# A change to a kernel

A Trainium2 kernel in raw Bass. Each change is traced through the code before it is run; then its result is given, and at the end why.

## The inputs

From the reference program:

~~~python
D_MODEL = 2048
BATCH = 1
SEQ = 256
DEPTH = 1
HEAD_DIM = 128
LRU_BLOCKS = 6
LRU_BD = 128
LRU_W = LRU_BLOCKS * LRU_BD
LRU_C = 8.0
CONV_W = 4
SWA_HEADS = 6
SWA_W = SWA_HEADS * HEAD_DIM
DILATED_PATTERNS = ((128, 1), (512, 4), (2048, 16))
SB_HEADS = 4
SB_W = SB_HEADS * HEAD_DIM
MIX_W = LRU_W + SWA_W + SB_W
IN_W = 2 * LRU_W + 3 * SWA_W + 3 * SB_W
Q_BLOCK = 128
REL_BUCKETS = 32
REL_MAX_DIST = 2048
PEER_HEADS = 8
PEER_NKEYS = 128
PEER_EXPERTS = PEER_NKEYS * PEER_NKEYS
PEER_DQ = 256
PEER_TOPK = 16
TOK_BLOCK = 128
NEG_INF = -1e30
EPS = 1e-6
kernel_name = "hybrid_lru_dilated_stickbreak_peer_block"
_drawn_inputs = setup_inputs
def setup_inputs(seed: int = 0) -> dict:
    key = jax.random.key(seed)
    ks = jax.random.split(key, 24)
    D = D_MODEL
    f32 = jnp.float32
    def nrm(k, shape, s):
        return jax.random.normal(k, shape, f32) * s
    u = jax.random.uniform(ks[13], (DEPTH, LRU_W), f32, minval=0.9, maxval=0.999)
    sig = u ** (1.0 / LRU_C)
    lam = jnp.log(sig) - jnp.log1p(-sig)
    return {
        "x": nrm(ks[0], (BATCH, SEQ, D), 1.0),
        "c": nrm(ks[1], (BATCH, D), 1.0),
        "w_mod": nrm(ks[2], (DEPTH, D, 6 * D), 0.5 * D ** -0.5),
        "b_mod": nrm(ks[3], (DEPTH, 6 * D), 0.02),
        "norm_mix": 1.0 + nrm(ks[4], (DEPTH, D), 0.02),
        "norm_ffn": 1.0 + nrm(ks[5], (DEPTH, D), 0.02),
        "w_in": nrm(ks[6], (DEPTH, D, IN_W), D ** -0.5),
        "conv_w": nrm(ks[7], (DEPTH, CONV_W, LRU_W), CONV_W ** -0.5),
        "conv_b": nrm(ks[8], (DEPTH, LRU_W), 0.02),
        "lru_w_rec": nrm(ks[9], (DEPTH, LRU_BLOCKS, LRU_BD, LRU_BD), LRU_BD ** -0.5),
        "lru_b_rec": nrm(ks[10], (DEPTH, LRU_W), 0.02),
        "lru_w_in": nrm(ks[11], (DEPTH, LRU_BLOCKS, LRU_BD, LRU_BD), LRU_BD ** -0.5),
        "lru_b_in": nrm(ks[12], (DEPTH, LRU_W), 0.02),
        "lru_lambda": lam,
        "rel_bias": nrm(ks[14], (REL_BUCKETS, SWA_HEADS), 0.1),
        "gnorm_lru": 1.0 + nrm(ks[15], (DEPTH, LRU_W), 0.02),
        "gnorm_swa": 1.0 + nrm(ks[16], (DEPTH, SWA_W), 0.02),
        "gnorm_sb": 1.0 + nrm(ks[17], (DEPTH, SB_W), 0.02),
        "w_out": nrm(ks[18], (DEPTH, MIX_W, D), MIX_W ** -0.5),
        "peer_wq": nrm(ks[19], (DEPTH, D, PEER_HEADS * PEER_DQ), D ** -0.5),
        "peer_subkeys": nrm(ks[20], (DEPTH, PEER_HEADS, 2, PEER_NKEYS, PEER_DQ // 2), (PEER_DQ // 2) ** -0.5),
        "peer_u": nrm(ks[21], (DEPTH, PEER_EXPERTS, D), D ** -0.5),
        "peer_v": nrm(ks[22], (DEPTH, PEER_EXPERTS, D), 1.0),
        "final_norm": 1.0 + nrm(ks[23], (D,), 0.02),
    }
def setup_inputs(seed=0):
    import zlib
    import numpy as np
    out = dict(_drawn_inputs(seed))
    spreads = {}
    factors = {'norm_mix': 3.73,
     'conv_b': 2.819,
     'lru_b_rec': 31.574,
     'lru_b_in': 24.613,
     'rel_bias': 3.337,
     'gnorm_lru': 96.27,
     'gnorm_swa': 99.625,
     'gnorm_sb': 124.255,
     'final_norm': 23.201,
     'norm_ffn': 18.718}
    for name, (base, spread) in spreads.items():
        noise = np.random.default_rng([zlib.crc32(name.encode()), seed]).standard_normal(out[name].shape)
        drawn = base * np.exp(spread * noise) if base else spread * noise
        out[name] = jnp.asarray(drawn.astype(out[name].dtype))
    for name, factor in factors.items():
        out[name] = (out[name] * factor).astype(out[name].dtype)
    return out
~~~

## The kernel

This version passes the check below. Parts that the changes do not touch are left out, as marked.

~~~python
from contextlib import ExitStack
import concourse.bass as bass
import numpy as np
from concourse import mybir
P = 128
F32 = mybir.dt.float32
F32R = mybir.dt.float32r
I32 = mybir.dt.int32
U32 = mybir.dt.uint32
ALU = mybir.AluOpType
ACT = mybir.ActivationFunctionType
AX = mybir.AxisListType
T = 256
TT = T // P
D = 2048
KD = D // P
EPS = 1e-6
LRU_N, SWA_H, SB_H = 6, 6, 4
CONV_W = 4
LRU_C = 8.0
HEAD_SCALE = 128.0 ** -0.5
PATTERNS = ((128, 1), (512, 4), (2048, 16))
BUCKETS, MAX_DIST = 32, 2048
NEG_INF = -1e30
TAKEN = -3.0e38
PEER_H, TOPK = 8, 16
HC = 2 * PEER_H
NB = 128
XA, QC, KC, VC, QB, KB, VB, GA, NZ = 0, 6, 10, 14, 18, 24, 30, 36, 42
N_OUT = NZ
N_WQ = N_OUT + KD
N_U = N_WQ + KD
W_RING = 4
# ... lines 34 to 37 left out
M_ALL = M_G2 + KD
M_RING = 2
M_RING0 = 4
GB = 2
FIRST = 12
EARLY = 20
LAG = 24
NV = NB // GB
assert LAG % (4 * GB) == 0
TAILS = LAG // GB // 4
V_TAIL = NV - 4 * TAILS + 2
GT = 4
TQ = 4
TW = T // TQ
SPREADS = T // GT
HOT_RING = 4
PAR = {}
# ... lines 55 to 60 left out
N_PAR = _at
CST = {"ident": (0, P), "iota": (P, P)}
N_CST = 2 * P
MIX = {"after": (0, P), "strict": (P, T), "bar": (P + T, T), "times": (P + 2 * T, T)}
N_MIX = P + 3 * T
N_SHIFT = T + P
class Steps:
    def __init__(self, engine, sem):
        self.engine, self.sem, self.n = engine, sem, 0
    def did(self, ins):
        ins.then_inc(self.sem, 1)
        self.n += 1
        return self.n
    def settle(self, n=None):
        self.engine.wait_ge(self.sem, self.n if n is None else n)
def hybrid_block(nc, xT, par, cst, mixc, shifts, relb, wmod, wst, lruw, subk, vtab, rel_dram, gates_dram, res_dram, out):
    ctx = ExitStack()
    with ctx:
        def sem(name):
            return ctx.enter_context(nc.semaphore(name))
        base = (nc.sbuf_base + 31) // 32 * 32
        size = (nc.sbuf_usable_end - base) // 4 - 8
        ctx.enter_context(nc.sbuf_tensor("slab", [P, size], F32))
        def at(name, kb, shape, dt=F32):
            assert kb * 256 + int(np.prod(shape)) <= size, name
            return nc.alloc_sbuf_tensor_at(name, [P, *shape], dt, offset=base + int(kb * 1024))
        par_sb = at("par_sb", 0, [N_PAR])
        cst_sb = at("cst_sb", 1, [N_CST])
        ones = at("ones", 2, [P])
        small = at("small", 2.5, [256])
        modv = at("modv", 3.5, [6, KD])
        coef = at("coef", 4, [2, KD])
        ms = at("ms", 4.25, [3, T])
        rstd = at("rstd", 7.25, [3, T])
        picks = at("picks", 10.25, [3, T])
        wraw = at("wraw", 13.5, [W_RING, KD, P])
        wlo = at("wlo", 13.5, [W_RING, KD, P], F32R)
        hid = at("hid", 45.5, [KD, T])
        h_lo = at("h_lo", 45.5, [KD, T], F32R)
        h32 = at("h32", 157.5, [KD, T])
        x0 = at("x0", 157.5, [KD, T])
        squares0 = at("squares0", 61.5, [KD, T])
        mod_ring0 = at("mod_ring0", 77.5, [M_RING0, D])
        relw = at("relw", 109.5, [SWA_H, P])
        rel_rows = at("rel_rows", 112.5, [SWA_H, N_SHIFT])
        shifts_sb = at("shifts_sb", 127.5, [N_SHIFT])
        relb_sb = at("relb_sb", 130, [SWA_H])
        z = at("z", 61.5, [GA, T])
        cx = at("cx", 97.5, [LRU_N, T])
        rg = at("rg", 103.5, [LRU_N, T])
        ig = at("ig", 109.5, [LRU_N, T])
        th = at("th", 115.5, [LRU_N, T])
        vs = at("vs", 121.5, [TT, SWA_H + SB_H, P])
        relbias = at("relbias", 131.5, [SWA_H, T])
        mix_sb = at("mix_sb", 145.5, [N_MIX])
        mod_ring = at("mod_ring", 173.5, [M_RING, D])
        mod_acc = [at("mod_acc0", 137.5, [D]), at("mod_acc1", 205.5, [D])]
        lw = at("lw", 213.5, [2, LRU_N, P])
        zs0, zs1 = at("zs0", 97.5, [SB_H, T]), at("zs1", 101.5, [SB_H, P])
        e0, e1 = at("e0", 103.5, [SB_H, T]), at("e1", 107.5, [SB_H, P])
        sp0, sp1 = at("sp0", 109.5, [SB_H, T]), at("sp1", 113.5, [SB_H, P])
        yc = at("yc", 61.5 + QC, [SB_H, T])
        l1 = at("l1", 97.5, [SWA_H, T])
        l0 = at("l0", 109.5, [SWA_H, P])
        pt0 = at("pt0", 61.5 + QB, [SWA_H, T])
        pt1 = at("pt1", 61.5 + KB, [SWA_H, P])
        squares1 = at("squares1", 97.5, [KD, T])
        sq_ring = at("sq_ring", 61.5, [4, T])
        res = at("res", 189.5, [KD, T])
        h_hi = at("h_hi", 61.5, [KD, T], F32R)
        qry = at("qry", 213.5, [4, T])
        eqs = at("eqs", 205.5, [PEER_H, T])
        k = 77.5
        score = at("score", k, [TT, HC, P]); k += 16
        left = at("left", k, [TT, HC, P]); k += 16
        cand = at("cand", k, [PEER_H, T]); k += 8
        cleft = at("cleft", k, [PEER_H, T]); k += 8
        subk_sb = at("subk_sb", k, [HC, P]); k += 8
        top_v = at("top_v", k, [TT, HC, TOPK]); k += 2
        top_i = at("top_i", k, [TT, HC, TOPK], U32); k += 2
        top_f = at("top_f", k, [TT, HC, TOPK]); k += 2
        best_i = at("best_i", k, [PEER_H, TOPK], I32); k += 0.5
        half_i = at("half_i", k, [PEER_H, TOPK], I32); k += 0.5
        half_f = at("half_f", k, [PEER_H, TOPK]); k += 0.5
        pick_t = at("pick_t", k, [TT, 3, PEER_H, TOPK]); k += 3
        assert k <= 157.5
        gstage = at("gstage", 85.5, [2, NB, TW])
        hot_a = at("hot_a", 173.5, [HOT_RING, GT, P])
        hot_b = at("hot_b", 181.5, [HOT_RING, GT, P])
        whi = at("whi", 77.5, [W_RING, KD, P], F32R)
        vraw = at("vraw", 109.5, [2 * GB, D])
        vlo = at("vlo", 109.5, [2 * GB, D], F32R)
# ... lines 153 to 158 left out
        phi = at("phi", 189.5, [2, GB, T], F32R)
        act_u = at("act_u", 193.5, [LAG, T])
        y0 = at("y0", 141.5, [D])
        res2 = at("res2", 109.5, [KD, T])
        squares3 = at("squares3", 61.5, [KD, T])
        ps = ctx.enter_context(nc.psum_tensor("ps", [P, 8, 512], F32))
        def banks(b, *shape):
            n = int(np.prod(shape))
            flat = ps[:, b:b + (n + 511) // 512, :].rearrange("p a b -> p (a b)")[:, 0:n]
            names = "abcd"[:len(shape)]
            if len(shape) == 1:
                return flat
            return flat.rearrange(f"p ({' '.join(names)}) -> p {' '.join(names)}",
                                  **{names[i]: shape[i] for i in range(1, len(shape))})
        ps_w = [banks(0, T), banks(1, T)]
        ps_modcol = banks(7, 3, KD)
        ps_gates = banks(2, 2, LRU_N, T)
        ps_vt = [banks(2, 4, P), banks(3, 4, P), banks(4, 4, P)]
        ps_bz0, ps_bz1 = banks(4, SB_H, T), banks(6, SB_H, P)
        ps_bo = banks(2, SB_H, T)
        ps_l1, ps_l0 = banks(5, SWA_H, T), banks(3, SWA_H, P)
        ps_pt0, ps_pt1 = banks(3, SWA_H, P), banks(5, 2, SWA_H, P)
        ps_so = banks(2, SWA_H, T)
        ps_ssq = [banks(5, 2, T)[:, 0], banks(5, 2, T)[:, 1], banks(6, T)]
        ps_sc = [banks(2 + i, TT, P) for i in range(4)]
        ps_spread = [banks(4 + i, GT, P) for i in range(HOT_RING)]
        ps_y0 = [banks(2 + i, 512) for i in range(4)]
        ps_y1 = [banks(6, 512), banks(7, 512)]
        def pcol(name, i=0, n=None):
            a, w = PAR[name]
            return par_sb[:, a + i:a + i + (w - i if n is None else n)]
        def mixcol(name, i=0):
            a, w = MIX[name]
            return mix_sb[:, a + i:a + w]
        ident, iota = cst_sb[:, 0:P], cst_sb[:, P:2 * P]
        csil = small[:, 0:KD]
# ... lines 195 to 197 left out
        stat = small[:, 112:112 + 4 * 8]
        def tile_of(tensor, i):
            return tensor[:, bass.ds(i, 1)].rearrange("p o t -> p (o t)")
        s_par, s_cst, s_x, s_rel, s_lruw, s_subk = (sem(n) for n in (
            "par_loaded", "cst_loaded", "x_loaded", "rel_loaded", "lru_weights_loaded", "subkeys_loaded"))
# ... lines 203 to 216 left out
        s_modacc, s_modcol, s_modread = sem("mod_tiles_added"), sem("mod_columns"), sem("mod_columns_read")
        s_wmm, s_wev = sem("chunk_products"), sem("chunks_evacuated")
        s_conv, s_gate, s_sig, s_a = sem("conv_done"), sem("gates_in_psum"), sem("sigmoids"), sem("a_and_tanh")
        s_var, s_sqrt, s_gelu = sem("lru_scale_squared"), sem("lru_scale"), sem("gate_branch_done")
        s_vt, s_vev = sem("v_transposed"), sem("v_evacuated")
        s_sl, s_slr, s_sm, s_se, s_sp = (sem("swa_logits"), sem("swa_logits_read"), sem("swa_shifted"),
                                         sem("swa_exp"), sem("swa_probs"))
        s_spt, s_spe, s_so = sem("swa_probs_transposed"), sem("swa_probsT_ready"), sem("swa_out")
        s_bz, s_bzr, s_bln, s_bsp = sem("sb_scores"), sem("sb_scores_read"), sem("sb_log"), sem("sb_softplus")
        s_baf, s_bx, s_bex, s_bp, s_bo = (sem("sb_after"), sem("sb_exponent"), sem("sb_expd"), sem("sb_weights"),
                                          sem("sb_out"))
        s_ya, s_yb, s_yc, s_y = sem("ya_ready"), sem("yb_ready"), sem("yc_ready"), sem("y_normed")
        s_sqk = sem("x1_tiles_squared")
        s_sc, s_scr = sem("peer_scores"), sem("peer_scores_read")
        s_gx, s_ge, s_pk, s_pkt, s_pkr = (sem("gate_shifted"), sem("gate_exp"), sem("picks_ready"),
                                          sem("picks_transposed"), sem("picks_read"))
        s_hot, s_gmm, s_gev = sem("one_hots"), sem("gates_spread"), sem("gates_staged")
        s_gst = [sem(f"gates_stored{q}") for q in range(TQ)]
        s_hhi, s_h1, s_h2 = sem("h_hi_tiles"), sem("h1_tiles"), sem("h2_tiles")
        s_whi, s_wlo, s_vhi, s_vlo = sem("w_hi_ready"), sem("w_lo_ready"), sem("v_hi_ready"), sem("v_lo_ready")
        s_pm, s_phi, s_plo = sem("weights_ready"), sem("weights_hi_ready"), sem("weights_lo_ready")
        s_y0mm, s_vmm, s_yadd = sem("y0_group_products"), sem("y1_products"), sem("y1_added")
        s_y0e, s_yt, s_x2, s_o, s_st = (sem("y0_evacuated"), sem("y_transposed"), sem("x2_tiles"), sem("out_tiles"),
                                        sem("out_stored"))
        block = ctx.enter_context(nc.Block())
        def stretch(engine, n0, n1, body, per=4):
            if n1 - n0 >= 2 * per:
                assert (n1 - n0) % per == 0
                with engine.Fori(0, (n1 - n0) // per) as i:
                    for j in range(per):
                        body((n0 + j) % per, i * per + (n0 + j), i, n0 + j)
            else:
                for n in range(n0, n1):
                    body(n % per, n, 0, n)
        def turns(i, n, ring, per=4):
            return i * (per // ring) + (n // ring + 1)
        @block.sync
        def _(sp):
            sp.dma_start(par_sb[:], par).then_inc(s_par, 16)
            sp.dma_start(x0[:], xT).then_inc(s_x, 16)
            def load_mod0(slot, n):
                sp.dma_start(mod_ring0[:, slot], wmod[bass.ds(n, 1)].rearrange("o p n -> (o p) n")).then_inc(s_m0[slot], 16)
            def load_w(slot, n):
                sp.dma_start(wraw[:, slot], wst[bass.ds(n, 1)].rearrange("o p k c -> (o p) k c")).then_inc(s_w[slot], 16)
# ... lines 261 to 266 left out
            def next_mod0(j, n, i, k):
                sp.wait_ge(s_modacc, n - M_RING0 + 1)
                load_mod0(j, n)
# ... lines 270 to 272 left out
            def load_mod(j, n, i, k):
                if not (isinstance(n, int) and n < M_G1 + M_RING):
                    sp.wait_ge(s_modacc, n - M_RING + 1)
                sp.dma_start(mod_ring[:, k % 2], wmod[bass.ds(n, 1)].rearrange("o p n -> (o p) n")).then_inc(s_m[k % 2], 16)
            for n in range(M_G1, M_G1 + 4):
                load_mod(0, n, 0, n)
            stretch(sp, M_G1 + 4, M_C2 + 8, load_mod)
            sp.wait_ge(s_wmm, NZ)
            sp.dma_start(res[:], xT).then_inc(s_x, 16)
            stretch(sp, M_C2 + 8, M_G2 + 8, load_mod)
            sp.dma_start(subk_sb[:], subk).then_inc(s_subk, 16)
            sp.wait_ge(s_wev, N_WQ)
            sp.dma_start(res_dram, res[:]).then_inc(s_spill, 16)
            stretch(sp, M_G2 + 8, M_ALL, load_mod)
            def load_v(j, n):
                sp.dma_start(vraw[:, j], vtab[bass.ds(n, 1)].rearrange("o p d -> (o p) d")).then_inc(s_v[j], 16)
            def load_g(half, n):
                sp.dma_start(gring[:, half].rearrange("p q b t -> p q (b t)"),
                             gates_dram[:, :, bass.ds(n * GB, GB), :].rearrange("q a b t -> a q (b t)")).then_inc(s_g[half], 16)
            lead = LAG + W_RING
            for g in range(2):
                for n in range(N_U + LAG + g * GB, N_U + LAG + (g + 1) * GB):
                    sp.wait_ge(s_wmm, n - W_RING + 1)
                    load_w(n % W_RING, n)
                if g == 0:
# ... lines 298 to 302 left out
            def next_group(half, n):
                sp.wait_ge(s_pm, n - 1)
                load_g(half, n)
                sp.wait_ge(s_vmm, n * 4 - 4)
                for j in range(GB):
                    load_v(half * GB + j, n * GB + j)
            with sp.Fori(0, (NB - lead) // 4) as i:
                for g in range(2):
                    for j in range(GB):
                        n = N_U + lead + g * GB + j
                        sp.wait_ge(s_wmm, i * 4 + (n - W_RING + 1))
                        load_w(n % W_RING, i * 4 + n)
                    next_group(g, i * 2 + (2 + g))
            def load_tail(slot, n):
                sp.dma_start(wraw[:, slot].rearrange("p k c -> p (k c)"),
                             vtab[bass.ds(n, 1)].rearrange("o p d -> (o p) d")).then_inc(s_w[slot], 16)
            for g in range(2):
                for j in range(GB):
                    m = N_U + NB + g * GB + j
                    sp.wait_ge(s_wmm, m - W_RING + 1)
                    load_tail(m % W_RING, (V_TAIL + g) * GB + j)
                next_group(g, V_TAIL - 2 + g)
# ... lines 325 to 331 left out
                        load_v(g * GB + j, i * (4 * GB) + ((n + 4) * GB + j))
                for g in range(2):
                    n = V_TAIL + g
                    sp.wait_ge(s_pm, i * 4 + (n + 1))
                    load_g(g, i * 4 + (n + 2))
                    sp.wait_ge(s_vmm, i * 16 + (n + 1) * 4)
                    for j in range(GB):
                        load_tail((N_U + NB + g * GB + j) % W_RING, i * (4 * GB) + ((n + 4) * GB + j))
            for g in range(2):
                sp.wait_ge(s_pm, NV - 3 + g)
                load_g(g, NV - 2 + g)
        @block.tensor
        def _(pe):
            mm = nc.tensor.matmul
            flip = nc.tensor.transpose
            def three(dst, hi, lo, src_hi, src_lo, first, last):
                mm(dst, hi, src_hi, start=first, stop=False)
                mm(dst, hi, src_lo, start=False, stop=False)
                return mm(dst, lo, src_hi, start=False, stop=last)
            def chunk(j, n, i, k, src=hid, evac=True, between=None, tiles=None):
                if evac:
                    pe.wait_ge(s_wev, n - 1)
                pe.wait_ge(s_w[j], turns(i, k, W_RING) * 16)
                for kk in range(KD):
                    if tiles:
                        pe.wait_ge(tiles[0], kk + 1)
                    r = mm(ps_w[k % 2], wraw[:, j, kk, :], src[:, kk, :], start=(kk == 0), stop=(kk == KD - 1))
                    if kk == KD - 1:
                        r.then_inc(s_wmm, 1)
                    if between:
                        between(kk)
            def sum_squares(dst, sq, tiles):
                for i, kk in enumerate(tiles):
                    r = mm(dst, ones[:], sq[:, kk, :], start=(i == 0), stop=(i == len(tiles) - 1))
                r.then_inc(s_ssq, 1)
            pe.wait_ge(s_ones, 1)
            pe.wait_ge(s_sq, 1)
            sum_squares(banks(7, T), squares0, range(KD))
            pe.wait_ge(s_relw, 1)
            for h in range(SWA_H):
                r = mm(ps[:, h, 0:N_SHIFT], relw[0:BUCKETS, h, :], shifts_sb[0:BUCKETS, :], start=True, stop=True)
            r.then_inc(s_relps, 1)
            def mod_columns(col, acc, by_quarters=False):
                for kk in range(KD):
                    if by_quarters and kk % 4 == 0:
                        pe.wait_ge(*((s_modlast, kk // 4 + 1) if kk // 4 < 3 else (s_modacc, M_G1)))
                    r = mm(ps_modcol[:, col, kk:kk + 1], mod_acc[acc][:, kk * P:(kk + 1) * P], ones[:, 0:1],
                           start=True, stop=True)
                r.then_inc(s_modcol, 1)
            pe.wait_ge(s_ms, 1)
# ... lines 382 to 396 left out
            stretch(pe, 10, 18, chunk)
            def turn_values(first, rounds):
                for g, (z0, h0) in enumerate(rounds):
                    for i in range(4):
                        tt, h = first[g][i]
                        r = flip(ps_vt[g][:, i, :], z[:, z0 + h, tt * P:(tt + 1) * P], ident)
                    r.then_inc(s_vt, 1)
            pe.wait_ge(s_sig, 2)
            pe.wait_ge(s_wev, 18)
            for h in range(SB_H):
                mm(ps_bz0[:, h, :], z[:, KC + h, 0:P], z[:, QC + h, :], start=True, stop=True)
# ... lines 408 to 428 left out
            r.then_inc(s_bo, 1)
            pe.wait_ge(s_wev, 30)
            pe.wait_ge(s_bx, 2)
            pe.wait_ge(s_modread, 2)
# ... lines 433 to 439 left out
            stretch(pe, 30, 36, chunk)
            pe.wait_ge(s_wev, 36)
            pe.wait_ge(s_slr, 2)
            turn_values([[(0, h) for h in range(4)], [(0, 4), (0, 5), (1, 0), (1, 1)], [(1, h) for h in range(2, 6)]],
# ... lines 444 to 467 left out
            sum_squares(ps_ssq[1], squares1, range(6, 12))
            def x1_square(tile, n, first=False, last=False):
                pe.wait_ge(s_sqk, n)
                r = mm(ps_ssq[2], ones[:], sq_ring[:, tile % 4, :], start=first, stop=last, skip_group_check=True)
                return r
            def out_chunk(j, n, i, k):
                chunk(j, n, i, k, tiles=(s_y,) if k == N_OUT else None)
                if k > N_OUT:
                    r = x1_square((k - N_OUT - 1) % 4, n - N_OUT, first=(k == N_OUT + 1 and isinstance(n, int)))
                    r.then_inc(s_ssq, 1)
# ... lines 478 to 481 left out
            for n in range(N_OUT + 12, N_WQ):
# ... lines 483 to 485 left out
                out_chunk(n % 4, n, 0, n)
            x1_square(3, KD, last=True).then_inc(s_ssq, 1)
            pe.wait_ge(s_subk, 16)
            def scores(hc):
                pe.wait_ge(s_wev, N_WQ + hc + 1)
                if hc >= 4:
                    pe.wait_ge(s_scr, hc - 3)
                for tt in range(TT):
                    r = mm(ps_sc[hc % 4][:, tt, :], qry[:, hc % 4, tt * P:(tt + 1) * P], subk_sb[:, hc, :],
                           start=True, stop=True)
                r.then_inc(s_sc, 1)
# ... lines 497 to 500 left out
            def h2_chunk(j, n, i, k):
                chunk(j, n, i, k, src=h32)
# ... lines 503 to 514 left out
            pe.wait_ge(s_pkr, 2)
            def spread(r_, n, first=False):
                pe.wait_ge(s_hot, n + 1)
                if not first:
                    pe.wait_ge(s_gev, n - (HOT_RING - 1))
                for t in range(GT):
                    r = mm(ps_spread[r_][:, t, :], hot_a[:, r_, t, :], hot_b[:, r_, t, :], start=True, stop=True)
                r.then_inc(s_gmm, 1)
            per = SPREADS // (EARLY - FIRST)
            pe.wait_ge(s_modread, 5)
            def chunk_and_spreads(j, n, i, k):
                def between(kk):
                    if (kk + 1) % (KD // per) == 0:
                        m = (k - N_U - FIRST) * per + kk // (KD // per)
                        spread(m % HOT_RING, i * (4 * per) + m, first=(m < HOT_RING and isinstance(n, int)))
                chunk(j, n, i, k, src=h32, between=between)
            for n in range(N_U + FIRST, N_U + FIRST + 4):
                chunk_and_spreads(n % 4, n, 0, n)
            stretch(pe, N_U + FIRST + 4, N_U + EARLY, chunk_and_spreads)
            def u_block(j, n, i, k):
                if k == N_U + EARLY:
                    pe.wait_ge(s_h, KD)
                pe.wait_ge(s_wlo, n - (N_U + EARLY - 1))
                pe.wait_ge(s_wev, n - 1)
                for kk in range(KD):
                    r = three(ps_w[k % 2], whi[:, j, kk, :], wlo[:, j, kk, :], h_hi[:, kk, :], h_lo[:, kk, :],
                              kk == 0, kk == KD - 1)
                r.then_inc(s_wmm, 1)
            for n in range(N_U + EARLY, N_U + LAG):
                u_block(n % 4, n, 0, n)
            v_ring = [(vhi[b], vlo[:, b]) for b in range(2 * GB)]
            w_ring = [tuple(w[:, (N_U + NB + b) % W_RING].rearrange("p k c -> p (k c)") for w in (whi, wlo))
                      for b in range(W_RING)]
            def v_group(half_, n, split, blocks, first=False, last=False):
                pe.wait_ge(s_plo, n + 1)
                for j in range(GB):
                    pe.wait_ge(split[0], split[1] + (j + 1))
                    wh, wl = phi[:, half_, j, 0:P], plo[:, half_, j, 0:P]
                    for u in range(4):
                        vh, vl = (v[:, u * 512:(u + 1) * 512] for v in blocks[j])
                        mm(ps_y0[u], wh, vh, start=(first and j == 0), stop=False, skip_group_check=True)
                        mm(ps_y0[u], wh, vl, start=False, stop=False, skip_group_check=True)
                        r = mm(ps_y0[u], wl, vh, start=False, stop=(last and j == GB - 1), skip_group_check=True)
                if last:
                    r.then_inc(s_y0mm, 1)
                for u in range(4):
                    if not (first and u < 2):
                        pe.wait_ge(s_yadd, n * 4 + (u - 1))
                    for j in range(GB):
                        wh, wl = phi[:, half_, j, P:T], plo[:, half_, j, P:T]
                        vh, vl = (v[:, u * 512:(u + 1) * 512] for v in blocks[j])
                        mm(ps_y1[u % 2], wh, vh, start=(j == 0), stop=False)
                        mm(ps_y1[u % 2], wh, vl, start=False, stop=False)
                        r = mm(ps_y1[u % 2], wl, vh, start=False, stop=(j == GB - 1))
                    r.then_inc(s_vmm, 1)
            def from_v(g, n, m, **kw):
                v_group(g, n, (s_vlo, m * GB), v_ring[g * GB:g * GB + GB], **kw)
            def from_w(g, n, m, **kw):
                v_group(g, n, (s_wlo, m - (N_U + EARLY)), w_ring[g * GB:g * GB + GB], **kw)
# ... lines 574 to 579 left out
            with pe.Fori(1, loops) as i:
                for g in range(2):
# ... lines 582 to 584 left out
                    from_v(g, i * 2 + g, i * 2 + g)
            def turn(i, last=False):
                for g in range(2):
                    from_v(g, i * 4 + (V_TAIL - 2 + g), i * 2 + (V_TAIL - 2 + g))
                for g in range(2):
                    from_w(g, i * 4 + (V_TAIL + g), i * (2 * GB) + (N_U + NB + g * GB), last=(last and g == 1))
# ... lines 591 to 595 left out
            for kk in range(KD):
                if kk >= 4:
                    pe.wait_ge(s_x2, kk - 3)
                flip(banks(kk % 4, TT, P)[:, 0, :], y0[:, kk * P:(kk + 1) * P], ident)
                flip(banks(kk % 4, TT, P)[:, 1, :], yacc[:, kk * P:(kk + 1) * P], ident).then_inc(s_yt, 1)
            for kk in range(KD):
                pe.wait_ge(s_sqk, KD + kk + 1)
# ... lines 603 to 605 left out
        def _(act):
            A = nc.scalar.activation
# ... lines 608 to 615 left out
            def root(n, m):
                act.wait_ge(s_ms, n)
                A(ms[:, 0:m, :], ms[:, 0:m, :], ACT.Sqrt).then_inc(s_root, 1)
# ... lines 619 to 621 left out
            def load_w(slot, n):
                act.dma_start(wraw[:, slot], wst[bass.ds(n, 1)].rearrange("o p k c -> (o p) k c")).then_inc(s_w[slot], 16)
            def multiplied(j, n, i, k):
                act.wait_ge(s_wmm, n + 1)
                load_w(j, n + 4)
            act.wait_ge(s_modacc, M_G1 - 3)
# ... lines 628 to 633 left out
            def evac(j, n, i, k):
                multiplied(j, n, i, k)
                A(tile_of(z, n if k < GA else n - GA), ps_w[k % 2], ACT.Copy).then_inc(s_wev, 1)
            stretch(act, 0, 12, evac)
            for g, (dst, bias) in enumerate(((rg, "b_rec"), (ig, "b_in"))):
# ... lines 639 to 654 left out
            stretch(act, 16, 19, evac)
            def values(first, m):
                for g in range(m):
                    act.wait_ge(s_vt, first + g + 1)
                    if first == 0:
                        A(vs[:, g, SWA_H:], ps_vt[g], ACT.Copy).then_inc(s_vev, 1)
                    elif g == 0:
                        A(vs[:, 0, 0:4], ps_vt[0], ACT.Copy).then_inc(s_vev, 1)
                    elif g == 1:
                        own.did(A(vs[:, 0, 4:6], ps_vt[1][:, 0:2], ACT.Copy))
                        A(vs[:, 1, 0:2], ps_vt[1][:, 2:4], ACT.Copy).then_inc(s_vev, 1)
                    else:
                        A(vs[:, 1, 2:6], ps_vt[2], ACT.Copy).then_inc(s_vev, 1)
# ... lines 668 to 697 left out
            stretch(act, 41, 42, evac)
            act.wait_ge(s_wev, NZ)
            A(z[:, 0:LRU_N], z[:, 0:LRU_N], ACT.Gelu_apprx_tanh).then_inc(s_gelu, 1)
            act.wait_ge(s_yc, 1)
            A(squares1[:, 12:16], yc[:], ACT.Square).then_inc(s_sq, 1)
# ... lines 703 to 707 left out
            def square_tile(j, n, i, k):
                multiplied(j, n, i, k)
                act.wait_ge(s_wev, n + 1)
                if not (isinstance(n, int) and n < N_OUT + 4):
                    act.wait_ge(s_ssq, n - (N_OUT + 4) + 1 + 4)
                A(sq_ring[:, (k - N_OUT) % 4, :], tile_of(res, n - N_OUT), ACT.Square).then_inc(s_sqk, 1)
            for n in range(N_OUT, N_OUT + 4):
                square_tile(n % 4, n, 0, n)
# ... lines 716 to 720 left out
            for kk in range(KD):
                A(h_hi[:, kk, :], hid[:, kk, :], ACT.Identity, bias=modv[:, 3, kk:kk + 1]).then_inc(s_hhi, 1)
            def score_out(hc):
                act.wait_ge(s_sc, hc + 1)
                A(score[:, :, hc, :], ps_sc[hc % 4], ACT.Copy).then_inc(s_scr, 1)
            for hc in range(HC):
                multiplied((N_WQ + hc) % 4, N_WQ + hc, 0, N_WQ + hc)
                if hc >= 4:
                    act.wait_ge(s_sc, hc - 3)
                A(qry[:, hc % 4, :], ps_w[hc % 2], ACT.Copy).then_inc(s_wev, 1)
                if hc:
                    score_out(hc - 1)
            def gelu(n, k, b):
                act.wait_ge(s_wmm, n + 1)
                A(tile_of(act_u, b % LAG), ps_w[k % 2], ACT.Gelu_apprx_tanh).then_inc(s_wev, 1)
            def early_gelu(b):
                n = N_U + b
                multiplied(n % 4, n, 0, n)
                gelu(n, n, b)
# ... lines 740 to 751 left out
            def w_hi(j, n, i, k):
                act.wait_ge(s_w[j], turns(i, k, W_RING) * 16)
                A(whi[:, j], wraw[:, j], ACT.Copy).then_inc(s_whi, 1)
            per = SPREADS // (EARLY - FIRST)
            for q in range(TQ):
                if q >= 2:
# ... lines 758 to 764 left out
                              ps_spread[r_].rearrange("p t b -> p b t"), ACT.Copy).then_inc(s_gev, 1)
                    early_gelu(b)
                    if q == TQ - 1:
                        act.wait_ge(s_gst[2], 16)
                        w_hi((N_U + b + 2) % 4, N_U + b + 2, 0, N_U + b + 2)
                act.wait_ge(s_gev, (q + 1) * 2 * per)
                act.dma_start(gates_dram[q], gstage[:, q % 2]).then_inc(s_gst[q], 16)
            def v_hi(b, i, m):
                act.wait_ge(s_v[b], i * 16 + (m + 1) * 16)
                A(vhi[b], vraw[:, b], ACT.Copy).then_inc(s_vhi, 1)
            def p_hi(half_, n):
                act.wait_ge(s_pm, n + 1)
                A(phi[:, half_], praw[:, half_], ACT.Copy).then_inc(s_phi, 1)
            for n in range(N_U + EARLY + 2, N_U + LAG):
                w_hi(n % 4, n, 0, n)
            for b in range(EARLY, LAG):
                gelu(N_U + b, b, b)
                if b < EARLY + GB:
                    n = N_U + b + 4
                    w_hi(n % 4, n, 0, n)
            v_hi(0, 0, 0)
            v_hi(1, 0, 0)
            p_hi(0, 0)
            def ahead(g, i, u_next=True):
                n = i * 2 + g
                if u_next:
                    for j in range(GB):
                        k = N_U + LAG + GB + g * GB + j
                        w_hi(k % 4, 0, i, k)
                k = LAG + g * GB
                gelu(i * (2 * GB) + (N_U + k), k, i * (2 * GB) + k)
                for j in range(GB):
                    k = (g + 1) * GB + j
                    v_hi(k % 4, i, k // 4)
                p_hi(1 - g, n + 1)
                k = LAG + g * GB + 1
                gelu(i * (2 * GB) + (N_U + k), k, i * (2 * GB) + k)
            loops = (NB - LAG) // (2 * GB)
            with act.Fori(0, loops - 1) as i:
                for g in range(2):
                    ahead(g, i)
            ahead(0, loops - 1)
            ahead(1, loops - 1, u_next=False)
            def v_next(g, i, n, m):
                for j in range(GB):
                    v_hi(g * GB + j, i, m)
                p_hi(g, n)
            def w_next(g, i):
                for j in range(GB):
                    k = N_U + NB + g * GB + j
                    w_hi(k % 4, 0, i, k)
                p_hi(g, i * 4 + (V_TAIL + g))
            turn = V_TAIL // 2 - 1
            with act.Fori(0, TAILS - 1) as i:
                v_next(1, i, i * 4 + (V_TAIL - 1), turn)
                w_next(0, i)
                w_next(1, i)
                v_next(0, i, i * 4 + (V_TAIL + 2), turn + 1)
            v_next(1, 0, NV - 3, turn + TAILS - 1)
            w_next(0, TAILS - 1)
            w_next(1, TAILS - 1)
# ... lines 826 to 834 left out
        def _(dve):
            V = nc.vector
# ... lines 837 to 856 left out
            own.did(V.tensor_tensor(csil, csil, pcol("c"), ALU.mult)); own.settle()
            def add_mod(q, kk, tile, loaded, done, first):
                dve.wait_ge(*loaded)
                col = csil[:, kk:kk + 1] if isinstance(kk, int) else csil[:, bass.ds(kk, 1)]
                if first:
                    V.tensor_scalar(mod_acc[q][:], tile, col, None, ALU.mult).then_inc(s_modacc, 1)
                else:
                    dve.wait_ge(s_modacc, done)
                    V.scalar_tensor_tensor(mod_acc[q][:], tile, col, mod_acc[q][:], ALU.mult,
                                           ALU.add).then_inc(s_modacc, 1)
            def mod0(j, n, i, k):
                add_mod(k // KD, i * 4 + k % KD, mod_ring0[:, j], (s_m0[j], turns(i, k, M_RING0) * 16), n, k % KD == 0)
            def mod_one(j, n, i, k):
                part, kk = (k - M_G1) // KD, (k - M_G1) % KD
                add_mod(part % 2, i * 4 + kk, mod_ring[:, k % 2], (s_m[k % 2], i * 32 + ((k - M_G1) // 2 + 1) * 16), n,
                        kk == 0)
# ... lines 873 to 895 left out
            for u in range(4):
                sl = slice(u * 512, (u + 1) * 512)
                r = V.scalar_tensor_tensor(mod_acc[1][:, sl], mod_ring0[:, n % 4, sl], csil[:, KD - 1:KD],
                                           mod_acc[1][:, sl], ALU.mult, ALU.add)
                r.then_inc(s_modlast if u < 3 else s_modacc, 1)
            dve.wait_ge(s_modcol, 2)
            V.tensor_tensor(modv[:, 0, :], ps_modcol[:, 1, :], pcol("b_mod", 0, KD), ALU.add).then_inc(s_modread, 1)
            def h_lower(hi, shift, base):
                for kk in range(KD):
                    dve.wait_ge(s_hhi, base + kk + 1)
                    V.scalar_tensor_tensor(h_lo[:, kk, :], hid[:, kk, :], modv[:, shift, kk:kk + 1],
                                           hi[:, kk, :].bitcast(F32), ALU.add, ALU.subtract).then_inc(s_h, 1)
            dve.wait_ge(s_relt, 16)
            dve.wait_ge(s_cst, 32)
# ... lines 910 to 926 left out
            for n in range(M_G1, M_G1 + 4):
                mod_one(n % 4, n, 0, n)
            dve.wait_ge(s_wev, LRU_N)
            for n in range(LRU_N):
                own.did(V.tensor_scalar(cx[:, n, :], z[:, XA + n, :], pcol("conv_w", 3 * LRU_N + n, 1),
# ... lines 932 to 959 left out
            def strict(w):
                return mixcol("strict")[:, 0:w].unsqueeze(1).to_broadcast([P, SB_H, w])
# ... lines 962 to 977 left out
            def swa_shift(i, l, src, width):
                dve.wait_ge(s_sl, i + 1)
                V.scalar_tensor_tensor(l[:], src, HEAD_SCALE, relbias[:, :, T - width:T], ALU.mult,
                                       ALU.add).then_inc(s_slr, 1)
                dve.wait_ge(s_slr, i + 1)
                top = stat[:, 8 * i:8 * i + SWA_H]
                own.did(V.tensor_reduce(top, l[:], AX.X, ALU.max)); own.settle()
                V.tensor_tensor(l[:], l[:], top.unsqueeze(2).to_broadcast([P, SWA_H, width]),
                                ALU.subtract).then_inc(s_sm, 1)
            def swa_probs(i, l, width):
                dve.wait_ge(s_se, i + 1)
                times = mixcol("times", T - width).unsqueeze(1).to_broadcast([P, SWA_H, width])
                own.did(V.tensor_tensor(l[:], l[:], times, ALU.mult)); own.settle()
                tot = stat[:, 16 + 8 * i:16 + 8 * i + SWA_H]
                own.did(V.tensor_reduce(tot, l[:], AX.X, ALU.add)); own.settle()
                own.did(V.reciprocal(tot, tot)); own.settle()
                V.tensor_tensor(l[:], l[:], tot.unsqueeze(2).to_broadcast([P, SWA_H, width]), ALU.mult).then_inc(s_sp, 1)
# ... lines 995 to 1001 left out
            dve.wait_ge(s_gelu, 1)
            dve.wait_ge(s_wmm, NZ)
            V.tensor_tensor(hid[:, 0:LRU_N], th[:], z[:, 0:LRU_N], ALU.mult).then_inc(s_ya, 1)
            dve.wait_ge(s_so, 1)
# ... lines 1006 to 1008 left out
            def y_tiles(mixer):
                for kk in range(*((0, 6), (6, 12), (12, 16))[mixer]):
                    src = hid[:, kk, :] if kk < 12 else yc[:, kk - 12, :]
                    V.scalar_tensor_tensor(hid[:, kk, :], src, pcol("gnorm", kk, 1), rstd[:, mixer, :], ALU.mult,
                                           ALU.mult).then_inc(s_y, 1)
            mean_root([(ps_ssq[0], 768), (ps_ssq[1], 768), (ps_ssq[2], 512)], 4, 2, y_tiles)
            def x1_tile(j, n, i, k):
                dve.wait_ge(s_wmm, n + 1)
                if k == N_OUT:
                    dve.wait_ge(s_x, 32)
                x_ = tile_of(res, n - N_OUT)
                V.scalar_tensor_tensor(x_, ps_w[k % 2], modv[:, 2, bass.ds(n - N_OUT, 1)], x_, ALU.mult,
                                       ALU.add).then_inc(s_wev, 1)
                m = k - N_OUT + M_C2 + 8
                mod_one(m % 4, n + (M_C2 + 8 - N_OUT), i, m)
# ... lines 1024 to 1092 left out
            dve.wait_ge(s_pkr, 2)
            def one_hots(r_, n, first=False):
                if not first:
                    dve.wait_ge(s_gmm, n - (HOT_RING - 1))
                V.tensor_tensor(hot_a[:, r_], iota.unsqueeze(1).to_broadcast([P, GT, P]),
                                picks[:, 0, bass.ds(n * GT, GT)].unsqueeze(2).to_broadcast([P, GT, P]), ALU.is_equal)
                for t in range(GT):
                    b, g = (picks[:, i, bass.ds(n * GT + t, 1)] for i in (1, 2))
                    r = V.tensor_scalar(hot_b[:, r_, t, :], iota, b, g, ALU.is_equal, ALU.mult)
                r.then_inc(s_hot, 1)
            for n in range(HOT_RING):
                one_hots(n, n, True)
            with dve.Fori(1, SPREADS // HOT_RING) as i:
                for r_ in range(HOT_RING):
                    one_hots(r_, i * HOT_RING + r_)
            def w_lo(j, n):
                dve.wait_ge(s_whi, n - (N_U + EARLY - 1))
                V.tensor_tensor(wlo[:, j], wraw[:, j], whi[:, j].bitcast(F32), ALU.subtract).then_inc(s_wlo, 1)
            def v_lo(b, n):
                dve.wait_ge(s_vhi, n + 1)
                V.tensor_tensor(vlo[:, b], vraw[:, b], vhi[b].bitcast(F32), ALU.subtract).then_inc(s_vlo, 1)
            def p_mul(half_, n, first=False):
                dve.wait_ge(s_g[half_], (n - half_) * 8 + 16)
                for j in range(GB):
                    b = n * GB + j
                    r = V.tensor_tensor(praw[:, half_, j].rearrange("p (q t) -> p q t", q=TQ),
                                        tile_of(act_u, b % LAG).rearrange("p (q t) -> p q t", q=TQ),
                                        gring[:, half_, :, j, :], ALU.mult)
                r.then_inc(s_pm, 1)
            def p_lo(half_, n):
                dve.wait_ge(s_phi, n + 1)
                V.tensor_tensor(plo[:, half_], praw[:, half_], phi[:, half_].bitcast(F32),
                                ALU.subtract).then_inc(s_plo, 1)
            for n in range(N_U + EARLY, N_U + LAG):
                w_lo(n % 4, n)
            own.did(V.memset(yacc[:], 0.0)); own.settle()
            for n in range(N_U + LAG, N_U + LAG + GB):
                w_lo(n % 4, n)
            dve.wait_ge(s_wev, N_U + GB)
            p_mul(0, 0)
            v_lo(0, 0)
            v_lo(1, 1)
            p_lo(0, 0)
            def add_y(n):
                for u in range(4):
                    dve.wait_ge(s_vmm, n * 4 + (u + 1))
                    y_ = yacc[:, u * 512:(u + 1) * 512]
                    if not isinstance(n, int) or n:
                        dve.wait_ge(s_yadd, n * 4 + (u - 3))
                    V.tensor_tensor(y_, y_, ps_y1[u % 2], ALU.add).then_inc(s_yadd, 1)
            def ahead(g, i, u_next=True, v_next=True):
                n = i * 2 + g
                if u_next:
                    for j in range(GB):
                        k = N_U + LAG + GB + g * GB + j
                        w_lo(k % 4, i * (2 * GB) + k)
                if v_next:
                    p_mul(1 - g, n + 1)
                    for j in range(GB):
                        k = (g + 1) * GB + j
                        v_lo(k % 4, i * (2 * GB) + k)
                    p_lo(1 - g, n + 1)
                add_y(n)
            loops = (NB - LAG) // (2 * GB)
            ahead(0, 0)
            ahead(1, 0)
            with dve.Fori(1, loops - 1) as i:
                for g in range(2):
                    ahead(g, i)
            ahead(0, loops - 1)
            ahead(1, loops - 1, u_next=False)
            def v_next(g, n, m):
                p_mul(g, n)
                for j in range(GB):
                    v_lo(g * GB + j, m * GB + j)
                p_lo(g, n)
                add_y(n - 1)
            def w_next(g, n, m):
                p_mul(g, n)
                for j in range(GB):
                    w_lo((N_U + NB + g * GB + j) % 4, m + j)
                p_lo(g, n)
                add_y(n - 1)
            with dve.Fori(0, TAILS - 1) as i:
                v_next(1, i * 4 + (V_TAIL - 1), i * 2 + (V_TAIL - 1))
                for g in range(2):
                    w_next(g, i * 4 + (V_TAIL + g), i * 4 + (N_U + NB + g * GB))
                v_next(0, i * 4 + (V_TAIL + 2), i * 2 + V_TAIL)
            v_next(1, NV - 3, V_TAIL - 1 + 2 * (TAILS - 1))
            for g in range(2):
                w_next(g, NV - 2 + g, N_U + NB + 4 * (TAILS - 1) + g * GB)
# ... lines 1184 to 1194 left out
        def _(pool):
            def load_mod(j, n, i, k):
                if not (isinstance(n, int) and n < M_G1 + M_RING):
                    pool.wait_ge(s_modacc, n - M_RING + 1)
                pool.dma_start(mod_ring[:, k % 2], wmod[bass.ds(n, 1)].rearrange("o p n -> (o p) n")).then_inc(s_m[k % 2], 16)
            pool.wait_ge(s_relrow, 1)
            pool.dma_start(rel_dram.rearrange("h (p e) -> p h e", p=P), rel_rows[:]).then_inc(s_reld, 16)
            pool.wait_ge(s_reld, 16)
            pool.dma_start(relbias[:], rel_dram[:, P - 1:P - 1 + P * (N_SHIFT - 1)].rearrange(
                "h (p e) -> p h e", p=P)[:, :, 0:T]).then_inc(s_relt, 16)
            pool.wait_ge(s_spill, 16)
            pool.wait_ge(s_vmm, (NV - 2) * 4)
            pool.dma_start(res2[:], res_dram).then_inc(s_back, 16)
            for q in range(4):
                pool.wait_ge(s_o, 4 * q + 4)
                pool.dma_start(out[:, 4 * q:4 * q + 4], res2[:, 4 * q:4 * q + 4]).then_inc(s_st, 16)
            pool.wait_ge(s_st, 64)
def t5_bucket(dist):
    exact = BUCKETS // 2
    large = exact + (np.log(np.maximum(dist, 1) / exact) / np.log(MAX_DIST / exact) * (BUCKETS - exact)).astype(np.int32)
    return np.where(dist < exact, dist, np.minimum(large, BUCKETS - 1))
# ... lines 1216 to 1218 left out
    def put(name, value):
        a, w = CST[name] if name in CST else (N_CST + MIX[name][0], MIX[name][1])
        cst[:, a:a + w] = value
# ... lines 1222 to 1232 left out
def kernel(x, c, w_mod, b_mod, norm_mix, norm_ffn, w_in, conv_w, conv_b, lru_w_rec, lru_b_rec, lru_w_in, lru_b_in,
# ... lines 1234 to 1237 left out
    A = np.asarray
    def cols(v):
        return A(v).reshape(-1, P).T
# ... lines 1241 to 1244 left out
    def chunks(w):
        return A(w).reshape(KD, P, -1, P).transpose(2, 1, 0, 3)
# ... lines 1247 to 1266 left out
    aps = {k: nc.dram_tensor(k, v.shape, mybir.dt.from_np(v.dtype), kind="ExternalInput").ap() for k, v in arrays.items()}
    gates = nc.dram_tensor("gates_dram", (TQ, P, NB, TW), F32, kind="Internal").ap()
    rel = nc.dram_tensor("rel_dram", (SWA_H, P * N_SHIFT), F32, kind="Internal").ap()
    kept = nc.dram_tensor("x1_dram", (P, KD, T), F32, kind="Internal").ap()
    out = nc.dram_tensor("out", (P, KD, T), F32, kind="ExternalOutput").ap()
# ... lines 1272 to 1276 left out
~~~

## The check

Each version is built for the chip and then run in the instruction-level simulator with its race detector on. The run must end, and the outputs must be finite and agree with the reference within bounds. A version can fail by a data race, a semaphore race, a deadlock, NaN or inf, wrong values, a read of memory that it has not written, or a refusal by the build. The simulator fills memory that was never written with NaN and refuses most reads of bytes that still belong to an earlier tile.

## Change 1, to the kernel above

~~~diff
--- before.py
+++ after.py
@@ -128,6 +128,7 @@
         sq_ring = at("sq_ring", 61.5, [4, T])
         res = at("res", 189.5, [KD, T])
         h_hi = at("h_hi", 61.5, [KD, T], F32R)
+        h_both = at("h_both", 45.5, [2, KD, T], F32R)
         qry = at("qry", 213.5, [4, T])
         eqs = at("eqs", 205.5, [PEER_H, T])
         k = 77.5
@@ -171,6 +172,7 @@
             return flat.rearrange(f"p ({' '.join(names)}) -> p {' '.join(names)}",
                                   **{names[i]: shape[i] for i in range(1, len(shape))})
         ps_w = [banks(0, T), banks(1, T)]
+        ps_u = [banks(0, 2, T), banks(1, 2, T)]
         ps_modcol = banks(7, 3, KD)
         ps_gates = banks(2, 2, LRU_N, T)
         ps_vt = [banks(2, 4, P), banks(3, 4, P), banks(4, 4, P)]
@@ -234,6 +236,7 @@
         s_gst = [sem(f"gates_stored{q}") for q in range(TQ)]
         s_hhi, s_h1, s_h2 = sem("h_hi_tiles"), sem("h1_tiles"), sem("h2_tiles")
         s_whi, s_wlo, s_vhi, s_vlo = sem("w_hi_ready"), sem("w_lo_ready"), sem("v_hi_ready"), sem("v_lo_ready")
+        s_usum, s_ugelu = sem("u_halves_added"), sem("u_gelus")
         s_pm, s_phi, s_plo = sem("weights_ready"), sem("weights_hi_ready"), sem("weights_lo_ready")
         s_y0mm, s_vmm, s_yadd = sem("y0_group_products"), sem("y1_products"), sem("y1_added")
         s_y0e, s_yt, s_x2, s_o, s_st = (sem("y0_evacuated"), sem("y_transposed"), sem("x2_tiles"), sem("out_tiles"),
@@ -344,10 +347,6 @@
         def _(pe):
             mm = nc.tensor.matmul
             flip = nc.tensor.transpose
-            def three(dst, hi, lo, src_hi, src_lo, first, last):
-                mm(dst, hi, src_hi, start=first, stop=False)
-                mm(dst, hi, src_lo, start=False, stop=False)
-                return mm(dst, lo, src_hi, start=False, stop=last)
             def chunk(j, n, i, k, src=hid, evac=True, between=None, tiles=None):
                 if evac:
                     pe.wait_ge(s_wev, n - 1)
@@ -535,10 +534,15 @@
                 if k == N_U + EARLY:
                     pe.wait_ge(s_h, KD)
                 pe.wait_ge(s_wlo, n - (N_U + EARLY - 1))
-                pe.wait_ge(s_wev, n - 1)
+                if isinstance(n, int) and n < N_U + EARLY + 2:
+                    pe.wait_ge(s_wev, n - 1)
+                else:
+                    pe.wait_ge(s_usum, n - (N_U + EARLY + 1))
                 for kk in range(KD):
-                    r = three(ps_w[k % 2], whi[:, j, kk, :], wlo[:, j, kk, :], h_hi[:, kk, :], h_lo[:, kk, :],
-                              kk == 0, kk == KD - 1)
+                    mm(ps_u[k % 2], whi[:, j, kk, :], h_both[:, :, kk, :], start=(kk == 0), stop=False,
+                       skip_group_check=True)
+                    r = mm(ps_u[k % 2][:, 1], wlo[:, j, kk, :], h_hi[:, kk, :], start=False, stop=(kk == KD - 1),
+                           skip_group_check=True)
                 r.then_inc(s_wmm, 1)
             for n in range(N_U + EARLY, N_U + LAG):
                 u_block(n % 4, n, 0, n)
@@ -777,8 +781,12 @@
                 A(phi[:, half_], praw[:, half_], ACT.Copy).then_inc(s_phi, 1)
             for n in range(N_U + EARLY + 2, N_U + LAG):
                 w_hi(n % 4, n, 0, n)
+            def late_gelu(b):
+                act.wait_ge(s_usum, b - (EARLY - 1))
+                u_ = tile_of(act_u, b % LAG)
+                A(u_, u_, ACT.Gelu_apprx_tanh).then_inc(s_ugelu, 1)
             for b in range(EARLY, LAG):
-                gelu(N_U + b, b, b)
+                late_gelu(b)
                 if b < EARLY + GB:
                     n = N_U + b + 4
                     w_hi(n % 4, n, 0, n)
@@ -791,14 +799,12 @@
                     for j in range(GB):
                         k = N_U + LAG + GB + g * GB + j
                         w_hi(k % 4, 0, i, k)
-                k = LAG + g * GB
-                gelu(i * (2 * GB) + (N_U + k), k, i * (2 * GB) + k)
+                late_gelu(i * (2 * GB) + (LAG + g * GB))
                 for j in range(GB):
                     k = (g + 1) * GB + j
                     v_hi(k % 4, i, k // 4)
                 p_hi(1 - g, n + 1)
-                k = LAG + g * GB + 1
-                gelu(i * (2 * GB) + (N_U + k), k, i * (2 * GB) + k)
+                late_gelu(i * (2 * GB) + (LAG + g * GB + 1))
             loops = (NB - LAG) // (2 * GB)
             with act.Fori(0, loops - 1) as i:
                 for g in range(2):
@@ -1123,13 +1129,21 @@
                 dve.wait_ge(s_phi, n + 1)
                 V.tensor_tensor(plo[:, half_], praw[:, half_], phi[:, half_].bitcast(F32),
                                 ALU.subtract).then_inc(s_plo, 1)
+            def u_sum(k, b):
+                dve.wait_ge(s_wmm, b + (N_U + 1))
+                V.tensor_reduce(tile_of(act_u, b % LAG), ps_u[k % 2].rearrange("p a t -> p t a"), AX.X,
+                                ALU.add).then_inc(s_usum, 1)
             for n in range(N_U + EARLY, N_U + LAG):
                 w_lo(n % 4, n)
             own.did(V.memset(yacc[:], 0.0)); own.settle()
-            for n in range(N_U + LAG, N_U + LAG + GB):
+            dve.wait_ge(s_wev, N_U + EARLY)
+            for j in range(GB):
+                u_sum(EARLY + j, EARLY + j)
+                n = N_U + LAG + j
                 w_lo(n % 4, n)
-            dve.wait_ge(s_wev, N_U + GB)
             p_mul(0, 0)
+            for b in range(EARLY + GB, LAG):
+                u_sum(b, b)
             v_lo(0, 0)
             v_lo(1, 1)
             p_lo(0, 0)
@@ -1148,10 +1162,15 @@
                         w_lo(k % 4, i * (2 * GB) + k)
                 if v_next:
                     p_mul(1 - g, n + 1)
+                k = LAG + g * GB
+                u_sum(k, i * (2 * GB) + k)
+                if v_next:
                     for j in range(GB):
                         k = (g + 1) * GB + j
                         v_lo(k % 4, i * (2 * GB) + k)
                     p_lo(1 - g, n + 1)
+                k = LAG + g * GB + 1
+                u_sum(k, i * (2 * GB) + k)
                 add_y(n)
             loops = (NB - LAG) // (2 * GB)
             ahead(0, 0)
~~~

### Trace

1. The hunks, in order.
- `h_both` at 45.5 KiB, `[2, KD, T]` F32R, over `h_lo` and `h_hi`.
- `ps_u`: banks 0 and 1 as `[2, T]`, the banks of `ps_w`.
- New semaphores `s_usum`, `s_ugelu`.
- `three` removed; it held no waits.
- `u_block`: blocks 20, 21 wait on `s_wev`, later ones on `s_usum`; two matmuls per `kk` into `ps_u`.
- ScalarE: `late_gelu` works in place on `act_u`, waits on `s_usum`, increments `s_ugelu`; it replaces `gelu` for blocks 20 to 127.
- VectorE: `u_sum` reduces `ps_u` into `act_u`; the wait `s_wev >= N_U + GB` becomes `N_U + EARLY`; `u_sum` calls enter the prologue and `ahead`.

2. Constants. N_OUT = 42, N_WQ = 58, N_U = 74; block b is chunk n = 74 + b. `loops` = (128 − 24)/4 = 26.

3. Layout. `KD*T*4` = 16 KiB, so `h_both[:, 0]` is 45.5 to 61.5 KiB (`h_lo`) and `h_both[:, 1]` is 61.5 to 77.5 KiB (`h_hi`). Who writes these bytes? Nobody under the name `h_both`: `h_lower` writes `h_lo`, ScalarE writes `h_hi`. The physical bytes are written before `pe.wait_ge(s_h, KD)` passes, since each `h_lo` tile follows `dve.wait_ge(s_hhi, ...)`. Whether the simulator accepts a read under an alias no instruction wrote is not settled by the printed lines; it stays an open risk.

4. Matmul legality and accumulation. The moving operand has 2 × 256 = 512 columns with a step of 4096 elements, inside one partition row. The output is 512 fp32 values, one bank. At kk = 0 the first matmul has `start=True` and writes all 512 columns, setting their bits. The second has `start=False` on columns 256 to 511 and adds. Later `kk` add everywhere. Half 0 holds whi·h_lo, half 1 holds whi·h_hi + wlo·h_hi; their sum is what `three` produced. `tensor_reduce` on VectorE has one PSUM input and an fp32 SBUF output, which is legal.

5. Bank reuse. Can PE overwrite a bank still being read? Blocks 20, 21 wait for `s_wev` 93, 94: the gelus of blocks 18, 19, the earlier readers. Block 22 waits for `s_usum >= 96 − 95 = 1`, which is `u_sum(20)`. Block 127 (n = 201) waits for 106, `u_sum(125)`, same bank. `u_sum(b)` waits for `s_wmm >= b + 75`, the block's last matmul. N_U is even, so the parities agree. Closed by `pe.wait_ge(s_usum, ...)`.

6. Deadlock in the prologue? VectorE: `w_lo` 94 to 97, then `u_sum(20)` needs block 20, which needs `s_wlo >= 1` and `s_wev >= 93`; both arrive. ScalarE `late_gelu(20)` needs `s_usum >= 1`, then `w_hi(98)` needs the load of slot 2, issued after `s_wmm >= 95`. `w_lo(98)` needs `s_whi >= 5`, given by it. `u_sum(21)` needs block 21, `s_wlo >= 2`. `w_hi(99)` follows `late_gelu(21)`. `u_sum(22)`, `u_sum(23)` need `s_usum` 1, 2 and `s_wlo` 3, 4. ScalarE then passes `late_gelu(22)`, `(23)`, `v_hi`, `p_hi(0, 0)`. No cycle.

7. Deadlock in `ahead`? Trip g = 0, i = 0: `w_lo(100)`, `(101)` need `w_hi`, first in ScalarE's trip, after loads gated on `s_wmm` 97, 98. `u_sum(24)` needs block 24 (`s_wlo >= 5`, `s_usum >= 3`). `late_gelu(24)` then frees `v_hi` and `p_hi(1, 1)`, which `v_lo` and `p_lo` need. `u_sum(25)` precedes `add_y(0)`. The PE order between u blocks and `from_v` in the loop is partly left out (lines 574 to 584) and is not guessed. The printed waits form no cycle. Total `s_usum` is 108, and `late_gelu(127)` waits for 127 − 19 = 108.

8. `u_sum` overwriting a slot that `p_mul` reads. In `ahead(0, 0)`, `p_mul(1, 1)` reads slots 2, 3, and `u_sum(24)` writes slot 0, read by `p_mul(0, 0)`. `p_lo(0, 0)` waited on `s_phi >= 1`, which follows `act.wait_ge(s_pm, 1)`, so that read had completed. Generally group n writes the slots of `p_mul(n)`, behind `p_lo(n)`. The earlier in-place gelu on that slot is a separate matter, taken in step 9.

9. Who tells VectorE that `late_gelu(b)` has finished? `s_ugelu` is incremented, and no printed line of the diff waits on it. Blocks 0 to 19 are covered by `dve.wait_ge(s_wev, N_U + EARLY)` = 94. From `p_mul(10)` (blocks 20, 21) on, order must come through other ScalarE semaphores.
- ScalarE's trip m (m = 2i + g) runs `w_hi` ×2, `late_gelu(24+2m)`, `v_hi` ×2, `p_hi(m+1)`, `late_gelu(25+2m)`.
- `p_mul(12)` reads blocks 24, 25, from trip 0; it is issued in VectorE's trip 11, after waits on `s_whi` from trips 1 to 11 and on `s_vhi`, `s_phi` from trips 1 to 10.
- Those increments are on completion of ScalarE instructions issued many places after the gelus. The Trainium skill's page "PSUM — Partial Sum Buffer" states that ScalarE's queue is strict FIFO; it does not state completion order in so many words.
- However, the gelu's own predecessor `gelu` wrote `act_u` with `s_wev`, and `p_mul` never waited on `s_wev` in the loop either; PE did, through `pe.wait_ge(s_wev, n - 1)`, and VectorE learned of it through `s_vmm` in `add_y`. That explicit chain PE-wait → `s_vmm` → VectorE is what the change removes: PE now waits on `s_usum` only.

10. Is any explicit chain left? The write of `late_gelu(20)` to slot 20 signals only `s_ugelu`. ScalarE has no printed wait on `s_ugelu` either, so no later ScalarE increment is tied by a semaphore to that write. What remains is a later instruction's completion on the same in-order engine. The page "VectorE: DVE Perf Modes" warns that same-engine succession does not make a write visible to the very next operation, but records that one intervening operation removes the staleness. Here dozens intervene, and VectorE waits on completion of later ScalarE work. In the tail: `p_mul(63)` reads blocks 126, 127; `late_gelu(127)` precedes `v_next` and `w_next` work whose `s_phi` increments VectorE awaits first. Physically the distance is large; formally the edge rests on in-order completion within ScalarE.

11. Removed `s_wev` increments. `s_wev` now stops at 94. The printed waits on it top out at 94 (block 21, VectorE). The epilogue lines are left out.

12. Weighing. Arithmetic, banks, counts and printed waits close. Two risks stay: the read under the new name `h_both` (step 3), and `p_mul`'s read of `act_u` after `late_gelu` (steps 9, 10). The second is the riskiest. `s_ugelu` is counted and never awaited, and the chain through `s_wev` that the old version had is gone. With no semaphore path from the gelu write to the `p_mul(10)` read or to the overwrite by `u_sum(44)`, a race report on `act_u` slot 20 is the most likely first failure, on every schedule if completion order is not credited.

Verdict before the run: it fails with a data race (chance of passing: 42 in 100).

### Result

The version read memory that it had not written, or went out of bounds.

~~~text
RuntimeError: Attempt to read data for sbuf tensor h_both_97 (id: 55) accessed memory that's potentially conflicting with
  - h_lo_61 (line 86, 
~~~

## Trying a fix

Step 3 left this fault as an open risk. `h_both_97`, id 55, is the reading tensor; `h_lo_61`, line 86, wrote the 45.5 to 61.5 KiB bytes. The message is cut after that entry. `h_hi` has the same slip, so both halves must be written under `h_both`.

~~~diff
--- before.py
+++ after.py
@@ -97,5 +97,6 @@
         wlo = at("wlo", 13.5, [W_RING, KD, P], F32R)
         hid = at("hid", 45.5, [KD, T])
-        h_lo = at("h_lo", 45.5, [KD, T], F32R)
+        h_both = at("h_both", 45.5, [2, KD, T], F32R)
+        h_lo = h_both[:, 0]
         h32 = at("h32", 157.5, [KD, T])
         x0 = at("x0", 157.5, [KD, T])
@@ -128,6 +129,5 @@
         sq_ring = at("sq_ring", 61.5, [4, T])
         res = at("res", 189.5, [KD, T])
-        h_hi = at("h_hi", 61.5, [KD, T], F32R)
-        h_both = at("h_both", 45.5, [2, KD, T], F32R)
+        h_hi = h_both[:, 1]
         qry = at("qry", 213.5, [4, T])
         eqs = at("eqs", 205.5, [PEER_H, T])
~~~

Both halves become views of one tensor, so writers and the wide matmul share its name; addresses and bytes stay the same. `h_lower` still overwrites `hid` tile by tile. The race of steps 9 and 10 should not appear: `hot_a` already relies on a later increment of its engine for an earlier write. Remaining risks are a left-out wait on `s_wev` above 94, the left-out order of the tensor engine, and a left-out use of either name. Chance of passing: 73 in 100.

The patched version passed the check.

The run confirms that the refusal came from the tensor's name and that no second fault followed; the patched version was not run on a chip. Line 86 in the message is not a write: it is the `return nc.alloc_sbuf_tensor_at(...)` line of `at`, which places the tensors, and the bytes of `h_lo` are written by `h_lower`. The printed part of the message names only `h_lo`; that `h_hi` would be refused too follows from the code, since the patch changed both halves at once. The patch only quiets the check: addresses, instructions and waits stay as they were, and it gives up no part of the change. The forecast's `hot_a` precedent is a VectorE write, while `late_gelu` runs on ScalarE; the pass shows only that no race was reported on `act_u`.

## Why change 1 failed

The check states that the simulator refuses most reads of bytes that still belong to an earlier tile. The message and the pass of the patch show what this means here: a tensor placed over written bytes does not take them over until those bytes are written under it. Before the change, `three` read `h_hi` and `h_lo` under the names that wrote them.

By the code only the checker objects: the bytes are the same, and `pe.wait_ge(s_h, KD)` follows every `h_lo` write, each behind `dve.wait_ge(s_hhi, ...)`. On a chip: not run.

The trace in hindsight. Step 3 reached the fault, "Nobody under the name `h_both`", then released it: "not settled by the printed lines; it stays an open risk". The check states that most reads of bytes still belonging to an earlier tile are refused, the message shows that this one is, and the diff adds a reader of `h_both` but no writer, so the refusal did not depend on the schedule.

Step 12 ranked the `act_u` race above it, though PE meets the `h_both` read in block 20, before any `late_gelu` can run. The patched version leaves `s_ugelu` unawaited in the printed lines and no race was reported. The forecast race needed a detector that gives no credit to later ScalarE increments on `s_whi`, `s_vhi`, `s_phi`. The printed kernel already leans on such credit on VectorE: `hot_a` is written without an increment, and PE reads it after `s_hot`, which a later instruction raises. That pass settles nothing about the chip.

To carry over. When a change adds a tensor allocated over existing ones and reads through it, check that every byte it reads has been written under that tensor (or a view of it) before the read. If such a byte was last written under another tensor, expect the simulator's refusal (it refuses most such reads), even behind correct waits, and before any race that can only occur after that read.
